# A change to a kernel

A Trainium2 kernel in raw Bass for eight cores. Each change is traced through the code before it is run; then its result is given, and at the end why.

## The inputs

From the reference program:

~~~python
D_MODEL = 1024
BATCH = 4
SEQ = 4096
DEPTH = 2
PLE_DIM = 256
POOL_WINDOWS = (2, 4, 8, 16)
N_POOL_GROUPS = 4
POOL_WIDTH = D_MODEL
POOL_GROUP_DIM = POOL_WIDTH // N_POOL_GROUPS
SGU_WIDTH = D_MODEL
SGU_CHUNK = 128
SGU_GROUPS = 8
SGU_GROUP_DIM = SGU_WIDTH // SGU_GROUPS
N_BRANCH = 2
IN_WIDTH = POOL_WIDTH + 2 * SGU_WIDTH + N_BRANCH * D_MODEL
D_FF = 4 * D_MODEL
EPS = 1e-6
kernel_name = "hybrid_pool_sgu_gated_block"
def setup_inputs(seed: int = 0) -> dict:
    key = jax.random.key(seed)
    ks = jax.random.split(key, 24)
    def nrm(k, shape, scale):
        return jax.random.normal(k, shape, jnp.float32) * scale
    def gain(k, shape):
        return 1.0 + 0.05 * jax.random.normal(k, shape, jnp.float32)
    L, D = DEPTH, D_MODEL
    return {
        "x": nrm(ks[0], (BATCH, SEQ, D), 1.0),
        "p": nrm(ks[1], (DEPTH, BATCH, SEQ, PLE_DIM), 1.0),
        "pre_mix_g": gain(ks[2], (L, D)),
        "w_in": nrm(ks[3], (L, D, IN_WIDTH), D ** -0.5),
        "b_in": nrm(ks[4], (L, IN_WIDTH), 0.02),
        "pool_w": nrm(ks[5], (L, N_POOL_GROUPS, POOL_GROUP_DIM, POOL_GROUP_DIM), POOL_GROUP_DIM ** -0.5),
        "pool_scale": gain(ks[6], (L, POOL_WIDTH)),
        "sgu_ln_g": gain(ks[7], (L, SGU_WIDTH)),
        "sgu_ln_b": nrm(ks[8], (L, SGU_WIDTH), 0.02),
        "sgu_w_s": nrm(ks[9], (L, SGU_GROUPS, SGU_CHUNK, SGU_CHUNK), SGU_CHUNK ** -0.5),
        "sgu_b_s": 1.0 + 0.1 * jax.random.normal(ks[10], (L, SGU_GROUPS, SGU_CHUNK), jnp.float32),
        "w_pa": nrm(ks[11], (L, POOL_WIDTH, D), POOL_WIDTH ** -0.5),
        "w_pb": nrm(ks[12], (L, SGU_WIDTH, D), SGU_WIDTH ** -0.5),
        "w_o": nrm(ks[13], (L, D, D), D ** -0.5),
        "post_mix_g": gain(ks[14], (L, D)),
        "pre_ffn_g": gain(ks[15], (L, D)),
        "w_ff1": nrm(ks[16], (L, D, D_FF), D ** -0.5),
        "w_ff2": nrm(ks[17], (L, D_FF, D), D_FF ** -0.5),
        "post_ffn_g": gain(ks[18], (L, D)),
        "w_ple_gate": nrm(ks[19], (L, D, D), D ** -0.5),
        "w_ple_proj": nrm(ks[20], (L, PLE_DIM, D), PLE_DIM ** -0.5),
        "post_ple_g": gain(ks[21], (L, D)),
    }
~~~

## The kernel

This version passes the check below. Parts that the changes do not touch are left out, as marked.

~~~python
import numpy as np
import concourse.bass as bass
import concourse.mybir as mybir
from contextlib import ExitStack
from concourse.bass_utils import run_bass_kernel_spmd
F32 = mybir.dt.float32
BF16 = mybir.dt.bfloat16
AF = mybir.ActivationFunctionType
ALU = mybir.AluOpType
D = 1024
L = 2
NCORES = 8
OWN = 2048
HALO = 128
NTOK = OWN + HALO
TT = 512
NTILE = 4
NPASS = NTILE // 2 * L
OWN0 = 32
COLS = OWN0 + TT
EPS = 1e-6
NBLK = 36
NCONST = L * 96 + 128 + 80
NWBUF = 4
BLK = 4096
# ... lines 26 to 31 stand in the diff
PRE, MIX, EPSN, FFO, PLE = range(5)
GRP = (1, 2, 4, 4, 1)
class Sig:
    def __init__(self, handle, per, step=1):
        self.h, self.step, self.n = handle, step, 0
        per = per if isinstance(per, (list, tuple)) else [per] * NPASS
# ... lines 38 to 40 left out
    def hit(self, p, i):
        self.n += 1
        assert self.n == self.base[p] + i + 1, (self.n, p, i)
        return self.h
# ... lines 45 to 47 left out
    def hit(self):
        self.n += 1
        return self.h
# ... lines 51 to 55 left out
    def wait_ge(self, sem, value):
        if self.seen.get(sem.name, 0) < value:
            self.seen[sem.name] = value
            self.e.wait_ge(sem, value)
# ... lines 60 to 65 left out
class Span:
    def __init__(self, p, s):
# ... lines 68 to 71 left out
        self.r = (16 if self.halo and self.l == 0 else OWN0, COLS)
        self.pr = (16 if self.halo else OWN0, COLS)
        self.n = self.r[1] - self.r[0]
        self.cbs, self.zcbs, self.pcbs = blocks(*self.r), blocks(*self.zr), blocks(*self.pr)
        self.early = self.st > 0 and self.l == 0
        self.last = self.l == L - 1
# ... lines 78 to 84 stand in the diff
class Stream:
    def __init__(self, sb, s):
        n = "AB"[s]
        self.s = s
        self.xoff = 16 if s == A else 32
        self.X = sb("X" + n, [128, 8, COLS - self.xoff], F32)
        self.off = [(0 if i in (0, 6) else 16) if s == A else 32 for i in range(7)]
        w5 = 8 * (COLS - self.off[5])
        both = sb("U56" + n, [128, w5 + 8 * (COLS - self.off[6])], BF16)
        self.U = [sb("U%d%s" % (i, n), [128, 8 * (COLS - self.off[i])], BF16)[:, :] for i in range(5)]
# ... lines 95 to 98 left out
    def u(self, i, c, a, b):
        w, o = COLS - self.off[i], self.off[i]
        return self.U[i][:, c * w + a - o: c * w + b - o]
    def flat(self, i, b0, n, dt=F32):
        ap = self.U[i][:, b0 // 2: b0 // 2 + n * (2 if dt == F32 else 1)]
        return ap.bitcast(F32) if dt == F32 else ap
    def f(self, units, c, a, b, nch=1):
        i, o = units[c // 4], self.off[units[c // 4]]
        ap = self.U[i].bitcast(F32).rearrange("p (c t) -> p c t", c=4)
        if nch == 1:
            return ap[:, c % 4, a - o: b - o]
        return ap[:, c % 4: c % 4 + nch, a - o: b - o]
    def x(self, c, a, b):
        return self.X[:, c, a - self.xoff: b - self.xoff]
# ... lines 113 to 125 left out
    def zslot(self, n):
        w = COLS - self.zoff
        return self.flat(6, n % self.zslots * w * 4, w)
def view(ap, cbl):
    return ap if len(cbl) == 1 else ap.rearrange("p (b w) -> p b w", b=2)
# ... lines 131 to 136 stand in the diff
    if j == MIX:
        return dc // 2
    return (4 if j == EPSN else 10) + 3 * (dc // 4) + dc % 4 - 1
def build_nc():
    nc = bass.Bass("TRN2", target_bir_lowering=False)
    xT = nc.dram_tensor("xT", [128, 8, NTOK], F32, kind="ExternalInput").ap()
    pT = nc.dram_tensor("pT", [L, 128, 2, NTOK], F32, kind="ExternalInput").ap()
    wst = nc.dram_tensor("wst", [L, NBLK, 128, BLK], F32, kind="ExternalInput").ap()
    cpack_d = nc.dram_tensor("cpack", [128, NCONST], F32, kind="ExternalInput").ap()
    bvbc_d = nc.dram_tensor("bvbc", [128, L * 1024], F32, kind="ExternalInput").ap()
    wsT_d = nc.dram_tensor("wsT", [128, L * 1024], F32, kind="ExternalInput").ap()
# ... lines 148 to 153 stand in the diff
        def sem(name):
            return es.enter_context(nc.semaphore(name))
        def sig(name, per):
            return Sig(sem(name), per)
# ... lines 158 to 166 stand in the diff
        CM = CPACK[:, L * 96:L * 96 + 128]
        PC = CPACK[:, L * 96 + 128:NCONST]
        ONEB = sb("ONEB", [128, 128], BF16)
        EPSC = sb("EPSC", [128, 1], F32)
        EPSD = sb("EPSD", [128, 1], F32)
        TMP = sb("TMP", [128, 3, 528], F32)
# ... lines 173 to 180 left out
        PS = es.enter_context(nc.psum_tensor("PS", [128, 8, 512], F32))
        S = (Stream(sb, A), Stream(sb, B))
# ... lines 183 to 187 left out
        WSF = S[A].flat(2, 0, 1024)
        WSLOW = S[A].flat(2, 6336, 1024, BF16)
        w_in = [Steps(sem("w%d" % i)) for i in range(NWBUF)]
        s_cst, s_xh, s_w0 = sem("cst"), sem("xh"), sem("w0first")
        s_x0 = [[sem("x0%s%d" % (n, d)) for d in range(4)] for n in "AB"]
        s_x1, s_out = [sem("x1A"), sem("x1B")], [sem("outA"), sem("outB")]
        s_early = [[sem("early%s%d" % (n, h)) for h in range(2)] for n in "AB"]
# ... lines 195 to 216 stand in the diff
        dHh, dNmr, dGh = sig("dHh", [9, 0, 0, 0]), sig("dNmr", 1), sig("dGh", [16, 0, 0, 0])
        dStep = Steps(sem("dStep"))
        def cv(l, vi, c):
            col = (l * 8 + vi) * 8 + c
            return CV[:, col:col + 1]
# ... lines 222 to 224 left out
        def ps(key, cbl):
            bks, w = tile[key], cbl[0][1]
            if len(bks) == 1:
# ... lines 228 to 233 stand in the diff
                if of is not None and j == first:
                    return of[B](p, 3)
            if j in (U1, Z1, GA1, GB1):
                return {U1: mU, Z1: mZ, GA1: mGA, GB1: mGB}[j][B](p, 7)
            if j == POOLW:
# ... lines 239 to 246 left out
        def tensor_program(e):
# ... lines 248 to 250 left out
            def banks(n, *ends):
                b = nxt[0] if nxt[0] + n <= 8 else 0
                nxt[0] = (b + n) % 8
                for bk in range(b, b + n):
                    for of in ring[bk]:
                        q.wait_ge(*of)
                    ring[bk] = ends
                return list(range(b, b + n))
            def block(p, j):
                i = BLOCK_AT[p, j]
                q.wait_ge(w_in[i % NWBUF].h, 16 * (i // NWBUF + 1))
                return i % NWBUF
# ... lines 263 to 280 left out
            def side(key, of, s, p, i0, b, rhs, ready, ends, cbl, between=None):
                per = 4 // len(cbl)
                for f0 in range(0, 4, per):
                    for fi in range(f0, f0 + per):
                        tile[key, s, p, i0 + fi] = banks(len(cbl), *ends(i0 + fi))
                    for k in range(8):
                        q.wait_ge(*ready(k))
                        for fi in range(f0, f0 + per):
                            for bk, (c0, w) in zip(tile[key, s, p, i0 + fi], cbl):
                                m = e.matmul(PS[:, bk, 0:w], WB[:, b, k * 512 + fi * 128: k * 512 + (fi + 1) * 128],
                                             rhs(k, c0, c0 + w), start=(k == 0), stop=(k == 7))
                            if k == 7:
# ... lines 293 to 298 stand in the diff
                end = {PRE: aRs[s](p, 0), MIX: aRs[s](p, 2), EPSN: dEp[s](p, 0), FFO: dEp[s](p, 2), PLE: aRs[s](p, 6)}[j]
                bks = tile["S%d" % j, s, p, 0] = banks(len(cbl), end)
                n = 8 // GRP[j]
                for c in range(n):
                    if GRP[j] == 1:
                        q.wait_ge(*aSq[s](p, 8 * j + c))
                    else:
                        q.wait_ge(*dSq[s](p, dsq(j, GRP[j] * (c + 1) - 1)))
                    for bk, (c0, w) in zip(bks, cbl):
                        m = e.matmul(PS[:, bk, 0:w], ONEB[:], S[s].u(1, c, c0, c0 + w), start=(c == 0), stop=(c == n - 1))
                m.then_inc(mS[s].hit(p, j), 1)
            def keep_warm(n):
                bk = banks(1)[0]
                for _ in range(n):
                    e.matmul(PS[:, bk, 0:128], ONEB[:], ONEB[:], start=True, stop=True)
            def mask_totals(p):
                q.wait_ge(*dWs(p, 2))
                for hh in range(2):
                    bk = banks(1, dMask(p, 4 * hh + 3))[0]
# ... lines 318 to 321 left out
            def halo_sums():
                q.wait_ge(*aHalo(0, 0))
                bk = banks(1, aHalo(0, 1))[0]
# ... lines 325 to 328 left out
            def halo_heads():
                q.wait_ge(*aN[A](0, 0))
                bk = banks(1, dGh(0, 14))[0]
# ... lines 332 to 336 left out
            def v_stage(s, p):
# ... lines 338 to 340 left out
                for c in g.chunks:
                    for half in range(2):
                        b = block(p, V0 + half)
                        i = 2 * (c - g.c0) + half
                        bk = banks(1, dVb[s](p, i))[0]
# ... lines 346 to 351 left out
            def sgu_head(s, p, h):
                for c in range(4):
                    q.wait_ge(*aN[s](p, c - SPAN[p][s].c0))
                bk = banks(1, dGa[s](p, h))[0]
                tile["SG", s, p, h] = [bk]
# ... lines 357 to 360 left out
            def fold(p):
                bp = block(p, POOLW)
                q.wait_ge(*dFold(p, 7))
                for half in range(2):
                    bw = block(p, PA0 + half)
                    for g in range(4):
                        for cc in range(2):
                            n = half * 4 + g
                            i = 2 * n + cc
                            bk = banks(1, aFold(p, n) if cc else dFold(p, 8 + n))[0]
# ... lines 371 to 399 left out
            for p in range(NPASS):
# ... lines 401 to 460 left out
                def o_ends(s, j):
                    def ends(i):
# ... lines 463 to 489 left out
                def ff2(s, j):
                    rows("F2", mF2, s, p, j, block(p, FF2 + j), lambda k, c0, c1: S[s].u(2 + k // 8, k % 8, c0, c1),
                         lambda k: dF[s](p, k), o_ends(s, FFO), SPAN[p][s].cbs, [0], 32, 128)
# ... lines 493 to 498 left out
                ff1(B, 2)
                ff1(A, 3, [0, 1])
                sums(B, p, EPSN)
# ... lines 502 to 513 stand in the diff
                    sums(A, p + 1, PRE)
                    mask_totals(p + 1)
            sums(B, NPASS - 1, PLE)
        def scalar_program(e):
            q = Waiter(e)
            def square(s, p, j, dc):
                g, T = SPAN[p][s], S[s]
                a, b = g.pr if j == PRE else g.r
                cbl = blocks(a, a + 1)
                if j == PRE:
                    src = T.x(dc, a, b)
                    if g.early:
                        src = T.f((5, 6), dc, a, b)
# ... lines 527 to 529 left out
                    else:
                        q.wait_ge(*dR[s](p - 1, 8 + dc))
                elif j == EPSN:
                    src = T.x(dc, a, b)
                    q.wait_ge(*dR[s](p, dc // 2))
# ... lines 535 to 540 stand in the diff
                    q.wait_ge(*(mO if j == MIX else mF2)[s](p, dc))
                if GRP[j] == 1:
                    out = T.u(1, dc, a, b)
                elif GRP[j] == 2:
                    out = T.part(2 + dc % 2, a, b)
                    if dc >= 2:
                        q.wait_ge(*dSq[s](p, dsq(j, dc - 1 - dc % 2)))
                else:
                    out = T.part(sq_parts(dc), a, b)
                    if dc >= 3:
                        q.wait_ge(*dSq[s](p, dsq(j, {3: 1, 4: 3, 5: 3, 6: 3, 7: 5}[dc])))
                e.activation(out=view(out, cbl), in_=src, func=AF.Square).then_inc(aSq[s].hit(p, 8 * j + dc), 1)
            def o_copy(s, p, j, oc):
                g = SPAN[p][s]
                q.wait_ge(*(mO if j == MIX else mF2)[s](p, oc))
# ... lines 556 to 561 stand in the diff
                    o_copy(s, p, j, oc)
            def rs_ln(s, p, j):
                g = SPAN[p][s]
# ... lines 565 to 567 left out
                if j == FFO:
                    q.wait_ge(*dEp[s](p, 2))
                    e.activation(out=rb, in_=rb, func=AF.Ln, scale=1.0).then_inc(aRs[s].hit(p, n), 1)
                else:
                    if j == PRE and g.early:
                        q.wait_ge(*dM[s](p - 1, 11))
                    q.wait_ge(*mS[s](p, j))
                    e.activation(out=view(rb, cbl), in_=ps(("S%d" % j, s, p, 0), cbl), func=AF.Ln, bias=EPSC[:, 0:1],
                                 scale=1.0 / D).then_inc(aRs[s].hit(p, n), 1)
# ... lines 577 to 582 left out
            def rsqrt(s, p, j):
                rs_ln(s, p, j)
                rs_exp(s, p, j)
# ... lines 586 to 590 left out
            def u(s, p, *every):
                for i in every:
                    in_chunk("U", mU, aU, AF.Gelu_apprx_tanh, 3, 8, s, p, i)
# ... lines 594 to 600 left out
            def z(s, p, *every):
                g, T = SPAN[p][s], S[s]
# ... lines 603 to 612 left out
            def v(s, p, *every):
                g = SPAN[p][s]
                for i in every:
                    c, half = i // 2 + g.c0, i % 2
# ... lines 617 to 629 left out
            def h_copy(s, p, *every):
                g = SPAN[p][s]
                for dc in every:
                    q.wait_ge(*dR[s](p, dc // 2))
                    e.activation(out=S[s].u(0, dc, *g.r), in_=S[s].x(dc, *g.r), func=AF.Identity,
                                 scale=cv(g.l, V_PREFFN, dc)).then_inc(aH[s].hit(p, dc), 1)
            def x_copy(s, p, *every):
                g = SPAN[p][s]
                for dc in every:
                    q.wait_ge(*dR[s](p, 4 + dc // 2))
                    e.activation(out=S[s].u(2, dc, *g.r), in_=S[s].x(dc, *g.r), func=AF.Copy).then_inc(aX[s].hit(p, dc), 1)
# ... lines 641 to 661 left out
            def squares(s, p, j, *every):
                for dc in every:
                    square(s, p, j, dc)
# ... lines 665 to 685 left out
            for p in range(NPASS):
# ... lines 687 to 798 left out
                squares(B, p, EPSN, 6)
                relu(B, p, 6)
                squares(B, p, EPSN, 7)
                relu(B, p, *range(7, 12))
                relu(A, p, *range(12, 24))
# ... lines 804 to 818 stand in the diff
                squares(A, p, PLE, 0)
                x_copy(B, p, 0)
                gate(A, p, 3)
                squares(A, p, PLE, 1)
                x_copy(B, p, 1, 2)
# ... lines 824 to 865 left out
        def vector_program(e):
            q = Waiter(e)
            def h_norm(s, p, *every):
                g, T = SPAN[p][s], S[s]
                a, b = g.pr
                for dc in every:
                    q.wait_ge(*aRs[s](p, 1))
                    src = T.f((5, 6), dc, a, b) if g.early else T.x(dc, a, b)
                    e.scalar_tensor_tensor(out=T.u(0, dc, a, b), in0=src, scalar=cv(g.l, V_PREMIX, dc), in1=T.rb(a, b),
                                           op0=ALU.mult, op1=ALU.mult).then_inc(dH[s].hit(p, dc), 1)
            def halo_norm():
                q.wait_ge(*aHalo(0, 2))
                for dc in range(8):
                    e.scalar_tensor_tensor(out=HH[:, dc, :], in0=XH[:, dc, :], scalar=cv(0, V_PREMIX, dc), in1=RBH,
                                           op0=ALU.mult, op1=ALU.mult).then_inc(dHh.hit(0, dc), 1)
                q.wait_ge(*dHh(0, 7))
                h3 = S[A].U[0].rearrange("p (c t) -> p c t", c=8)
                e.tensor_copy(out=h3[:, :, 0:16], in_=HH[:, :, 96:112]).then_inc(dHh.hit(0, 8), 1)
            def sgu_mask(p):
                w3 = WSF.rearrange("p (h t) -> p h t", h=8)
                q.wait_ge(*s_ws(p, 0))
# ... lines 887 to 896 stand in the diff
                    q.wait_ge(*mMask(p, h // 4))
                    sl = slice(h * 128, (h + 1) * 128)
                    e.scalar_tensor_tensor(out=BF[:, sl], in0=PS[:, tile["mask", A, p, h // 4][0], h % 4 * 128:h % 4 * 128 + 128],
                                           scalar=cv(p % L, V_LNB, h), in1=BF[:, sl], op0=ALU.mult,
                                           op1=ALU.add).then_inc(dMask.hit(p, h), 1)
            def pool(s, p, *every):
                g, T = SPAN[p][s], S[s]
# ... lines 904 to 906 left out
                for fc in every:
                    zt = T.zslot(8 * p + fc)
                    if not g.halo:
                        if fc >= 4:
                            c = 2 if (8 * p + fc) % T.zslots == 0 else 3
                            q.wait_ge(*aN[s](p, c - g.c0))
# ... lines 913 to 940 left out
            def v_bias(s, p, *every):
                g = SPAN[p][s]
                q.wait_ge(*s_bv(p, 0))
                for i in every:
                    c, half = i // 2 + g.c0, i % 2
# ... lines 946 to 951 left out
            def v_stats(s, p, *every):
                g = SPAN[p][s]
                for i in every:
                    c, half = i // 2 + g.c0, i % 2
# ... lines 956 to 983 left out
                                       in0=PS[:, tile["SG", s, p, h][0], :].rearrange("p (a t) -> p a t", a=4),
# ... lines 985 to 1015 left out
            def fold_copy(p, n):
                half, g = divmod(n, 4)
# ... lines 1018 to 1045 left out
            def o_copy(s, p, j, oc):
                g = SPAN[p][s]
                q.wait_ge(*aSq[s](p, 8 * j + oc))
                e.tensor_scalar(out=view(S[s].f(O_UNITS[j], oc, *g.r), g.cbs), in0=ps(("O" if j == MIX else "F2", s, p, oc), g.cbs),
                                scalar1=cv(g.l, O_GAIN[j], oc), scalar2=None, op0=ALU.mult).then_inc(
                    dO[s].hit(p, (0 if j == MIX else 4) + oc // 2), 1)
            def sq_add(s, p, j, *every):
                g, T = SPAN[p][s], S[s]
                for dc in every:
                    q.wait_ge(*aSq[s](p, 8 * j + dc))
                    if GRP[j] == 2:
                        s0, t, out = T.part(2, *g.r), T.part(3, *g.r), T.u(1, dc // 2, *g.r)
                    else:
                        s0, t = T.part(1, *g.r), T.part(sq_parts(dc), *g.r)
                        out = T.u(1, dc // 4, *g.r) if dc % 4 == 3 else s0
                        if dc % 4 > 1:
                            q.wait_ge(*dSq[s](p, dsq(j, dc - 1)))
                    e.tensor_tensor(out=out, in0=s0, in1=t, op=ALU.add).then_inc(dSq[s].hit(p, dsq(j, dc)), 1)
            def mul(s, p, j, d0):
                g, T = SPAN[p][s], S[s]
# ... lines 1066 to 1071 stand in the diff
                    q.wait_ge(*aO[s](p, n))
                    q.wait_ge(*aRs[s](p, 3 if j == MIX else 5))
                o = T.f(O_UNITS[j], d0, *g.r, 2)
                e.tensor_tensor(out=o, in0=o, in1=T.rb(*g.r).unsqueeze(1).broadcast_to([128, 2, g.n]), op=ALU.mult).then_inc(
                    dM[s].hit(p, {MIX: 0, FFO: 4, PLE: 8}[j] + d0 // 2), 1)
            def add(s, p, j, d0):
                g, T = SPAN[p][s], S[s]
                a, b = g.r
# ... lines 1080 to 1085 stand in the diff
            def add_ple(s, p, *every):
                g, T = SPAN[p][s], S[s]
                for dc in every:
                    q.wait_ge(*dM[s](p, 8 + dc // 2))
# ... lines 1090 to 1095 stand in the diff
                if n == 0:
                    q.wait_ge(*mS[s](p, EPSN))
                    e.tensor_scalar(out=view(rb, g.cbs), in0=ps(("S%d" % EPSN, s, p, 0), g.cbs), scalar1=1.0 / D, scalar2=EPS,
                                    op0=ALU.mult, op1=ALU.add).then_inc(dEp[s].hit(p, 0), 1)
                else:
                    q.wait_ge(*dEp[s](p, 0))
                    e.scalar_tensor_tensor(out=rb, in0=rb, scalar=EPS, in1=rb, op0=ALU.mult, op1=ALU.mult).then_inc(
                        dEp[s].hit(p, 1), 1)
            def ffn_mean(s, p):
                g = SPAN[p][s]
                rb = view(S[s].rb(*g.r), g.cbs)
                q.wait_ge(*dEp[s](p, 1))
                q.wait_ge(*mS[s](p, FFO))
                e.scalar_tensor_tensor(out=rb, in0=ps(("S%d" % FFO, s, p, 0), g.cbs), scalar=1.0 / D, in1=rb, op0=ALU.mult,
                                       op1=ALU.add).then_inc(dEp[s].hit(p, 2), 1)
# ... lines 1111 to 1130 left out
            for p in range(NPASS):
# ... lines 1132 to 1250 left out
                relu_sq(A, p, 13)
                ffn_eps(B, p, 1)
                relu_sq(A, p, *range(14, 24))
# ... lines 1254 to 1278 stand in the diff
                add(B, p, FFO, 0)
                gated(A, p, 0, 1)
                add(B, p, FFO, 2)
                mul(B, p, FFO, 4)
# ... lines 1283 to 1310 left out
        def gpsimd_program(e):
            q = Waiter(e)
            for i, (p, j) in enumerate(STREAM):
                b = i % NWBUF
                g = SPAN[p][A]
                if j == FF1 + 7:
                    for s in (A, B):
                        a = SPAN[p][s].r[0]
                        c0, n = HALO + SPAN[p][s].t * TT - (OWN0 - a), SPAN[p][s].n
                        q.wait_ge(*dT[B](p, 7))
                        e.dma_start(out=PB[s][:, :, 0:n], in_=pT[g.l, :, :, c0:c0 + n]).then_inc(s_p[s].hit(p, 0), 16)
                if i == 0:
                    q.wait_ge(s_x0[A][0], 16)
                    q.wait_ge(s_x0[A][1], 16)
                    e.dma_start(out=WB[:, 0, 0:2048], in_=wst[0, 0, :, 0:2048]).then_inc(s_w0, 16)
                    e.dma_start(out=WB[:, 0, 2048:BLK], in_=wst[0, 0, :, 2048:BLK]).then_inc(w_in[0].h, 16)
# ... lines 1327 to 1330 left out
                elif i < NWBUF:
                    q.wait_ge(s_xh, 16)
                else:
                    p0, j0 = STREAM[i - NWBUF]
# ... lines 1335 to 1343 stand in the diff
        def sync_program(e):
            q = Waiter(e)
            def x_early(s, t):
                c0 = HALO + t * TT
                q.wait_ge(*dR[s](1, 7))
                for h in range(2):
                    o = S[s].off[5 + h]
                    ap = S[s].U[5 + h].bitcast(F32).rearrange("p (c t) -> p c t", c=4)
                    e.dma_start(out=ap[:, :, OWN0 - o: COLS - o], in_=xT[:, 4 * h:4 * h + 4, c0:c0 + TT]).then_inc(
                        s_early[s][h], 16)
            def sgu_load(p):
                l = p % L
                if p:
# ... lines 1357 to 1364 stand in the diff
                    q.wait_ge(*dR[s](p, 8 + dc))
                    e.dma_start(out=outT[:, dc, t * TT:(t + 1) * TT], in_=S[s].x(dc, OWN0, COLS)).then_inc(s_out[s], 16)
            def x_next(s, t):
                T = S[s]
                q.wait_ge(s_out[s], 16 * 8)
                c0 = HALO + t * TT
                e.dma_start(out=T.X[:, :, OWN0 - T.xoff: COLS - T.xoff], in_=xT[:, :, c0:c0 + TT]).then_inc(s_x1[s], 16)
            for d in (0, 2):
                e.dma_start(out=S[A].X[:, 2 * d:2 * d + 2, :], in_=xT[:, 2 * d:2 * d + 2, HALO - 16:HALO + TT]).then_inc(
# ... lines 1374 to 1378 left out
            for d in range(4):
                e.dma_start(out=S[B].X[:, 2 * d:2 * d + 2, :], in_=xT[:, 2 * d:2 * d + 2, HALO + TT:HALO + 2 * TT]).then_inc(
# ... lines 1381 to 1385 left out
            for p in range(NPASS):
                if p < L:
                    for half in range(2):
# ... lines 1389 to 1394 stand in the diff
                    x_early(A, SPAN[p + 1][A].t)
                if more:
                    sgu_load(p + 1)
# ... lines 1398 to 1430 left out
def _build_wstream(inp):
    ws = np.zeros((L, NBLK, 128, BLK), np.float32)
    for l in range(L):
        w_in = inp["w_in"][l]
        order = [1024, 1536, 0, 2048, 2560, 3072, 512, 3584, 4096, 4608]
        for j, c0 in enumerate(order):
# ... lines 1437 to 1446 left out
        for half in range(2):
# ... lines 1448 to 1451 left out
def make_in_maps(inp):
    x, p = inp["x"], inp["p"]
    B, S, _ = x.shape
    wst = _build_wstream(inp)
# ... lines 1456 to 1464 left out
        for gi, c0 in enumerate((0, 1024, 3072, 4096)):
# ... lines 1466 to 1473 left out
        b, half = c // 2, c % 2
# ... lines 1475 to 1495 left out
    B, S, _ = inp["x"].shape
# ... lines 1497 to 1503 left out
        b, half = c // 2, c % 2
# ... lines 1505 to 1507 left out
~~~

## The check

Each version is built for the chip and then run in the instruction-level simulator with its race detector on. The run must end, and the outputs must be finite and agree with the reference within bounds. A version can fail by a data race, a semaphore race, a deadlock, NaN or inf, wrong values, a read of memory that it has not written, or a refusal by the build. The simulator fills memory that was never written with NaN and refuses most reads of bytes that still belong to an earlier tile.

## Change 1, to the kernel above

~~~diff
--- before.py
+++ after.py
@@ -26,6 +26,9 @@
 A, B = 0, 1
 (U0, U1, Z0, V0, V1, GA0, Z1, GA1, GB0, GB1, POOLW, PA0, PA1, PB0, PB1, O0, O1) = range(17)
 FF1, FF2, GATE0, PROJ, GATE1 = 17, 25, 33, 34, 35
+M2, M4, M5, M3, M1, M7, M6 = range(7)
+SLOT0 = NBLK
+SUMS_OF = {M2: 0, M5: 1, M1: 2, M7: 3, M6: 4}
 SHORT_BLKS = (POOLW, PROJ)
 V_PREMIX, V_POSTMIX, V_PREFFN, V_POSTFFN, V_POSTPLE, V_PSCALE, V_LNG, V_LNB = range(8)
 POOL_WINDOWS = (2, 4, 8, 16)
@@ -78,7 +81,11 @@
         self.c0 = -1 if self.halo and self.l == 0 else 0
         self.chunks = list(range(self.c0, 4))
 SPAN = [[Span(p, s) for s in (A, B)] for p in range(NPASS)]
-STREAM = [(p, j) for p in range(NPASS) for j in range(NBLK) if p < L or j != POOLW]
+def block_order(p):
+    if p < L:
+        return list(range(NBLK))
+    return [j for j in range(FF2) if j != POOLW] + [SLOT0 + n for n in range(14)] + list(range(GATE0, NBLK))
+STREAM = [(p, j) for p in range(NPASS) for j in block_order(p)]
 BLOCK_AT = {pj: i for i, pj in enumerate(STREAM)}
 FF1_ORDER = [(s, j * 4 + fi) for js in ((0, 1, 2), (3, 4, 5), (6, 7)) for s in (A, B) for j in js for fi in range(4)]
 FF1_AT = {si: n for n, si in enumerate(FF1_ORDER)}
@@ -131,6 +138,10 @@
 MIX_O, FFO_O, PLE_O = (2, 3), (6, 0), (3, 4)
 O_UNITS = {MIX: MIX_O, FFO: FFO_O, PLE: PLE_O}
 O_GAIN = {MIX: V_POSTMIX, FFO: V_POSTFFN}
+IN_ORDER = tuple(range(8))
+ODD_EVEN, EVEN_ODD = (1, 3, 5, 7, 0, 2, 4, 6), (0, 2, 4, 6, 1, 3, 5, 7)
+def ffo_chunk(s, p, n):
+    return (IN_ORDER if p < L else (ODD_EVEN, EVEN_ODD)[s])[n]
 def sq_parts(dc):
     return (1, 2, 3, 2)[dc % 4]
 def dsq(j, dc):
@@ -148,6 +159,7 @@
     bsbc_d = nc.dram_tensor("bsbc", [128, L * 1024], F32, kind="ExternalInput").ap()
     outT = nc.dram_tensor("outT", [128, 8, OWN], F32, kind="ExternalOutput").ap()
     wfold = nc.dram_tensor("wfold", [L, 2, 128, BLK], BF16, kind="Internal").ap()
+    wsum = nc.dram_tensor("wsum", [L, 5, 2, 128, BLK], BF16, kind="Internal").ap()
     with ExitStack() as es:
         def sb(name, shape, dt):
             return es.enter_context(nc.sbuf_tensor(name, shape, dt))
@@ -158,9 +170,10 @@
         def pair(name, per, per_a=None):
             return Sig(sem(name + "A"), per_a or per), Sig(sem(name + "B"), per)
         WB = sb("WB", [128, NWBUF, BLK], BF16)
-        BF = sb("BF", [128, 1024], F32)
-        WSB = sb("WSB", [128, 1024], BF16)
-        VB = sb("VB", [128, 1024], F32)
+        SG = sb("SG", [128, 2560], F32)
+        BF, VB = SG[:, 0:1024], SG[:, 1024:2048]
+        WSB = SG[:, 2048:2560].bitcast(BF16)
+        OB = SG[:, :].bitcast(BF16).rearrange("p (s c) -> p s c", s=5)
         CPACK = sb("CPACK", [128, NCONST], F32)
         CV = CPACK[:, 0:L * 64]
         BIN = CPACK[:, L * 64:L * 96]
@@ -195,22 +208,27 @@
         s_p = [Sig(sem("pA"), 1, 16), Sig(sem("pB"), 1, 16)]
         s_ws, s_bs, s_bv = (Sig(sem(n), 1, 16) for n in ("ws", "bs", "bv"))
         s_fold = [[sem("fold%d%d" % (l, h)) for h in range(2)] for l in range(L)]
+        s_sum = [sem("sumout%d" % l) for l in range(L)]
         v_halo = [10, 8, 8, 8]
         mU, mZ, mV = pair("mU", 8), pair("mZ", 8), pair("mV", 8, v_halo)
         mGA, mGB, mSG = pair("mGA", 8), pair("mGB", 8), pair("mSG", 8)
         mPA, mPB, mO = pair("mPA", 8), pair("mPB", 8), pair("mO", 8)
-        mF1, mF2, mG, mE = pair("mF1", 32), pair("mF2", 8), pair("mG", 8), pair("mE", 8)
-        mS = pair("mS", 5)
+        mF1, mF2, mG, mE = pair("mF1", 32), pair("mF2", [8, 8, 0, 0]), pair("mG", 8), pair("mE", 8)
+        mS, mW = pair("mS", 5), sig("mW", [0, 0, 28, 28])
         mMask, mFold, mHalo = sig("mMask", 2), sig("mFold", [16, 16, 0, 0]), sig("mHalo", [2, 0, 0, 0])
         aU, aZ, aV = pair("aU", 8), pair("aZ", 8), pair("aV", 8, v_halo)
         aGA, aGB, aN = pair("aGA", 8), pair("aGB", 8), pair("aN", 4, [5, 4, 4, 4])
-        aSq, aO, aR = pair("aSq", 40), pair("aO", 8), pair("aR", 32)
+        aSq, aO, aR = pair("aSq", 40), pair("aO", [8, 8, 4, 4]), pair("aR", 32)
+        aW = sig("aW", [0, 0, 16, 16])
         aH, aX, aG, aRs = pair("aH", 8), pair("aX", 8), pair("aG", 8), pair("aRs", 8)
         aVr, aFold, aHalo = sig("aVr", 2), sig("aFold", [8, 8, 0, 0]), sig("aHalo", [3, 0, 0, 0])
         dH, dP, dT = pair("dH", 8), pair("dP", 8), pair("dT", 8)
         dBn, dGa, dGb = pair("dBn", 4, [5, 4, 4, 4]), pair("dGa", 8), pair("dGb", 8)
         dPA, dPm, dPB = pair("dPA", 8), pair("dPm", 8), pair("dPB", 8)
-        dO, dSq, dF = pair("dO", 8), pair("dSq", 16), pair("dF", 32)
+        dO, dSq, dF = pair("dO", [8, 8, 4, 4]), pair("dSq", 16), pair("dF", 32)
+        dSum, dT4, dT3 = sig("dSum", [8, 8, 0, 0]), sig("dT4", [0, 0, 4, 4]), sig("dT3", [0, 0, 4, 4])
+        dT1, dT7, dT6 = (sig(n, [0, 0, 4, 4]) for n in ("dT1", "dT7", "dT6"))
+        dW = sig("dW", [0, 0, 32, 32])
         dM, dR, dE, dEp = pair("dM", 12), pair("dR", 16), pair("dE", 8), pair("dEp", 3)
         dInit, dVb = sig("dInit", [3, 0, 0, 0]), pair("dVb", 8, v_halo)
         dWs, dMask, dFold = sig("dWs", 3), sig("dMask", 8), sig("dFold", [16, 16, 0, 0])
@@ -228,6 +246,8 @@
                 return PS[:, bks[0], 0:w]
             return PS[:, bks[0]:bks[0] + 2, 0:w]
         def block_free(p, j):
+            if j >= SLOT0:
+                return mW(p, 2 * (j - SLOT0) + 1)
             if j in (V0, V1):
                 return mV[B](p, 7)
             for first, of in ((U0, mU), (Z0, mZ), (Z1, None), (GA0, mGA), (GA1, None), (GB0, mGB)):
@@ -293,6 +313,27 @@
                                 m.then_inc(of[s].hit(p, i0 + fi), 1)
                         if k == 1 and f0 == 0 and between is not None:
                             between()
+            def seven(p, i, rows4=range(4)):
+                for r in rows4:
+                    if i in (M2, M4, M5):
+                        ends = {M2: (aW(p, 2 * r + 1),), M4: (dW(p, r),), M5: (dW(p, 4 + r),)}[i]
+                    else:
+                        ends = (dW(p, {M3: 9 + 2 * r, M1: 17 + 2 * r, M7: 24 + r, M6: 28 + r}[i]),)
+                    b = block(p, SLOT0 + 2 * i + r // 2)
+                    bk = banks(1, *ends)[0]
+                    tile["W", A, p, 4 * i + r] = [bk]
+                    s, c0 = {M2: (A, 0), M4: (A, 16), M5: (B, 16), M3: (B, 0), M1: (A, 0), M7: (A, 16), M6: (B, 0)}[i]
+                    for k in range(16):
+                        if i == M2:
+                            q.wait_ge(*dF[A](p, k))
+                        elif i == M5:
+                            q.wait_ge(*dF[B](p, 16 + k))
+                        else:
+                            q.wait_ge(*{M4: dT4, M3: dT3, M1: dT1, M7: dT7, M6: dT6}[i](p, k // 4))
+                        at = (r % 2) * 2048 + k * 128
+                        m = e.matmul(PS[:, bk, :], WB[:, b, at:at + 128],
+                                     S[s].u(2 + (c0 + k) // 8, (c0 + k) % 8, OWN0, COLS), start=(k == 0), stop=(k == 15))
+                    m.then_inc(mW.hit(p, 4 * i + r), 1)
             def sums(s, p, j):
                 g = SPAN[p][s]
                 cbl = g.pcbs if j == PRE else g.cbs
@@ -502,12 +543,19 @@
                 ff1(A, 3, [2, 3])
                 for s, j in ((A, 4), (A, 5), (B, 3), (B, 4), (B, 5), (A, 6), (A, 7), (B, 6), (B, 7)):
                     ff1(s, j)
-                for s, j in ((A, 0), (A, 1), (B, 0), (B, 1), (A, 2), (A, 3), (A, 4), (B, 2), (B, 3), (B, 4),
-                             (A, 5), (A, 6), (A, 7), (B, 5)):
-                    ff2(s, j)
-                sums(A, p, FFO)
-                ff2(B, 6)
-                ff2(B, 7)
+                if p < L:
+                    for s, j in ((A, 0), (A, 1), (B, 0), (B, 1), (A, 2), (A, 3), (A, 4), (B, 2), (B, 3), (B, 4),
+                                 (A, 5), (A, 6), (A, 7), (B, 5)):
+                        ff2(s, j)
+                    sums(A, p, FFO)
+                    ff2(B, 6)
+                    ff2(B, 7)
+                else:
+                    for i in (M2, M4, M5, M3, M1, M7):
+                        seven(p, i)
+                    seven(p, M6, [0])
+                    sums(A, p, FFO)
+                    seven(p, M6, [1, 2, 3])
                 ple(A, p, lambda: sums(B, p, FFO))
                 ple(B, p, lambda: sums(A, p, PLE))
                 if p + 1 < NPASS:
@@ -535,6 +583,9 @@
                 elif j == PLE:
                     src = T.f(PLE_O, dc, a, b)
                     q.wait_ge(*dE[s](p, dc))
+                elif j == FFO and p >= L:
+                    src = T.f(FFO_O, ffo_chunk(s, p, dc), a, b)
+                    q.wait_ge(*dW(p, ((dc, 20 + dc), (8 + 2 * dc, 24 + dc))[s][dc // 4]))
                 else:
                     cbl = g.cbs
                     src = ps(("O" if j == MIX else "F2", s, p, dc), cbl)
@@ -556,6 +607,16 @@
                 e.activation(out=view(S[s].f(O_UNITS[j], oc, *g.r), g.cbs), in_=ps(("O" if j == MIX else "F2", s, p, oc), g.cbs),
                              func=AF.Identity, scale=cv(g.l, O_GAIN[j], oc)).then_inc(
                     aO[s].hit(p, (0 if j == MIX else 4) + oc // 2), 1)
+            def part_copy(p, i, r):
+                q.wait_ge(*mW(p, 4 * i + r))
+                src = ps(("W", A, p, 4 * i + r), [(0, TT)])
+                if i == M2:
+                    e.activation(out=S[A].f(FFO_O, 2 * r + 1, OWN0, COLS), in_=src, func=AF.Copy).then_inc(aW.hit(p, 2 * r), 1)
+                    e.activation(out=S[B].f(FFO_O, 2 * r + 1, OWN0, COLS), in_=src, func=AF.Copy, scale=-1.0).then_inc(
+                        aW.hit(p, 2 * r + 1), 1)
+                else:
+                    s, n = ((A, 8) if i == M4 else (B, 12))
+                    e.activation(out=S[s].f(FFO_O, 2 * r, OWN0, COLS), in_=src, func=AF.Copy).then_inc(aW.hit(p, n + r), 1)
             def o_chunk(s, p, j, oc):
                 square(s, p, j, oc)
                 if oc % 2:
@@ -804,15 +865,36 @@
                 relu(B, p, *range(12, 24))
                 relu(A, p, *range(24, 32))
                 relu(B, p, *range(24, 32))
-                for s, oc in ((A, 0), (A, 1), (B, 0), (B, 1), (A, 2), (A, 3), (A, 4), (B, 2), (B, 3), (B, 4),
-                              (A, 5), (A, 6), (A, 7)):
-                    o_chunk(s, p, FFO, oc)
-                rsqrt(A, p, FFO)
-                o_chunk(B, p, FFO, 5)
-                x_copy(A, p, 0, 1, 2, 3)
-                o_chunk(B, p, FFO, 6)
-                x_copy(A, p, 4, 5, 6, 7)
-                o_chunk(B, p, FFO, 7)
+                if p < L:
+                    for s, oc in ((A, 0), (A, 1), (B, 0), (B, 1), (A, 2), (A, 3), (A, 4), (B, 2), (B, 3), (B, 4),
+                                  (A, 5), (A, 6), (A, 7)):
+                        o_chunk(s, p, FFO, oc)
+                    rsqrt(A, p, FFO)
+                    o_chunk(B, p, FFO, 5)
+                    x_copy(A, p, 0, 1, 2, 3)
+                    o_chunk(B, p, FFO, 6)
+                    x_copy(A, p, 4, 5, 6, 7)
+                    o_chunk(B, p, FFO, 7)
+                else:
+                    for r in range(4):
+                        part_copy(p, M2, r)
+                    part_copy(p, M4, 0)
+                    for r in (1, 2, 3):
+                        part_copy(p, M4, r)
+                        squares(A, p, FFO, r - 1)
+                    squares(A, p, FFO, 3)
+                    for r in range(4):
+                        part_copy(p, M5, r)
+                    squares(B, p, FFO, 0, 1, 2, 3)
+                    squares(A, p, FFO, 4, 5, 6, 7)
+                    squares(B, p, FFO, 4)
+                    rsqrt(A, p, FFO)
+                    squares(B, p, FFO, 5)
+                    x_copy(A, p, 0, 1, 2)
+                    squares(B, p, FFO, 6)
+                    x_copy(A, p, 3, 4, 5)
+                    squares(B, p, FFO, 7)
+                    x_copy(A, p, 6, 7)
                 rsqrt(B, p, FFO)
                 sigmoid_table()
                 gate(A, p, 0, 1, 2)
@@ -887,10 +969,10 @@
                 e.tensor_tensor(out=w3, in0=w3, in1=CM.unsqueeze(1).broadcast_to([128, 8, 128]),
                                 op=ALU.mult).then_inc(dWs.hit(p, 0), 1)
                 q.wait_ge(*dWs(p, 0))
-                e.tensor_copy(out=WSB[:], in_=WSF).then_inc(dWs.hit(p, 1), 1)
+                e.tensor_copy(out=WSB, in_=WSF).then_inc(dWs.hit(p, 1), 1)
             def sgu_low(p):
                 q.wait_ge(*dWs(p, 1))
-                e.tensor_tensor(out=WSLOW, in0=WSF, in1=WSB[:], op=ALU.subtract).then_inc(dWs.hit(p, 2), 1)
+                e.tensor_tensor(out=WSLOW, in0=WSF, in1=WSB, op=ALU.subtract).then_inc(dWs.hit(p, 2), 1)
             def sgu_bias(p, *every):
                 q.wait_ge(*s_bs(p, 0))
                 for h in every:
@@ -1066,6 +1148,8 @@
                 if j == PLE:
                     q.wait_ge(*dE[s](p, d0 + 1))
                     q.wait_ge(*aRs[s](p, 7))
+                elif j == FFO and p >= L:
+                    q.wait_ge(*aRs[s](p, 5))
                 else:
                     n = (0 if j == MIX else 4) + d0 // 2
                     q.wait_ge(*dO[s](p, n))
@@ -1080,6 +1164,12 @@
                 if p == 2 and j == MIX:
                     q.wait_ge(s_x1[s], 16)
                 q.wait_ge(*dM[s](p, (0 if j == MIX else 4) + d0 // 2))
+                if j == FFO and p >= L:
+                    for dc in (d0, d0 + 1):
+                        m = e.scalar_tensor_tensor(out=T.x(dc, a, b), in0=T.f(FFO_O, dc, a, b), scalar=cv(g.l, V_POSTFFN, dc),
+                                                   in1=T.x(dc, a, b), op0=ALU.mult, op1=ALU.add)
+                    m.then_inc(dR[s].hit(p, 4 + d0 // 2), 1)
+                    return
                 xv = T.X[:, d0:d0 + 2, a - T.xoff: b - T.xoff]
                 e.tensor_tensor(out=xv, in0=xv, in1=T.f(O_UNITS[j], d0, a, b, 2), op=ALU.add).then_inc(
                     dR[s].hit(p, (0 if j == MIX else 4) + d0 // 2), 1)
@@ -1090,6 +1180,71 @@
                     xv = T.x(dc, *g.r)
                     e.scalar_tensor_tensor(out=xv, in0=T.f(PLE_O, dc, *g.r), scalar=cv(g.l, V_POSTPLE, dc), in1=xv,
                                            op0=ALU.mult, op1=ALU.add).then_inc(dR[s].hit(p, 8 + dc), 1)
+            def hidden(s, c0):
+                return S[s].U[2 + c0 // 8].rearrange("p (c t) -> p c t", c=8)[:, c0 % 8:c0 % 8 + 4, OWN0 - S[s].off[2]:COLS - S[s].off[2]]
+            def t4(p, n):
+                q.wait_ge(*dF[A](p, 16 + 4 * n + 3))
+                t = hidden(A, 16 + 4 * n)
+                e.tensor_tensor(out=t, in0=t, in1=hidden(A, 4 * n), op=ALU.subtract).then_inc(dT4.hit(p, n), 1)
+            def t3(p, n):
+                q.wait_ge(*dF[B](p, 16 + 4 * n + 3))
+                t = hidden(B, 4 * n)
+                e.tensor_tensor(out=t, in0=t, in1=hidden(B, 16 + 4 * n), op=ALU.subtract).then_inc(dT3.hit(p, n), 1)
+            def t1(p, n):
+                q.wait_ge(*mW(p, 4 * M2 + 3))
+                q.wait_ge(*dT4(p, n))
+                t = hidden(A, 4 * n)
+                e.tensor_tensor(out=t, in0=t, in1=hidden(B, 16 + 4 * n), op=ALU.add).then_inc(dT1.hit(p, n), 1)
+            def t7(p, n):
+                q.wait_ge(*mW(p, 4 * M4 + 3))
+                q.wait_ge(*dT1(p, n))
+                t = hidden(A, 16 + 4 * n)
+                e.tensor_tensor(out=t, in0=t, in1=hidden(A, 4 * n), op=ALU.add).then_inc(dT7.hit(p, n), 1)
+            def t6(p, n):
+                q.wait_ge(*mW(p, 4 * M3 + 3))
+                t = hidden(B, 4 * n)
+                e.tensor_tensor(out=t, in0=t, in1=hidden(A, 4 * n), op=ALU.add).then_inc(dT6.hit(p, n), 1)
+            def part_add(p, i, r):
+                q.wait_ge(*mW(p, 4 * i + r))
+                src = ps(("W", A, p, 4 * i + r), [(0, TT)])
+                a0, a1 = (S[A].f(FFO_O, 2 * r + h, OWN0, COLS) for h in range(2))
+                b0, b1 = (S[B].f(FFO_O, 2 * r + h, OWN0, COLS) for h in range(2))
+                if i == M4:
+                    q.wait_ge(*aW(p, 8 + r))
+                    e.tensor_tensor(out=a1, in0=a1, in1=src, op=ALU.add).then_inc(dW.hit(p, r), 1)
+                elif i == M5:
+                    q.wait_ge(*aW(p, 12 + r))
+                    e.tensor_tensor(out=a0, in0=a0, in1=src, op=ALU.subtract).then_inc(dW.hit(p, 4 + r), 1)
+                elif i == M3:
+                    q.wait_ge(*aW(p, 12 + r))
+                    e.tensor_tensor(out=b0, in0=b0, in1=src, op=ALU.add).then_inc(dW.hit(p, 8 + 2 * r), 1)
+                    e.tensor_tensor(out=b1, in0=b1, in1=src, op=ALU.add).then_inc(dW.hit(p, 9 + 2 * r), 1)
+                elif i == M1:
+                    q.wait_ge(*dW(p, 9 + 2 * r))
+                    e.tensor_tensor(out=a0, in0=a0, in1=src, op=ALU.add).then_inc(dW.hit(p, 16 + 2 * r), 1)
+                    e.tensor_tensor(out=b1, in0=b1, in1=src, op=ALU.add).then_inc(dW.hit(p, 17 + 2 * r), 1)
+                elif i == M7:
+                    q.wait_ge(*dW(p, 16 + 2 * r))
+                    e.tensor_tensor(out=a0, in0=a0, in1=src, op=ALU.add).then_inc(dW.hit(p, 24 + r), 1)
+                else:
+                    q.wait_ge(*dW(p, 17 + 2 * r))
+                    e.tensor_tensor(out=b1, in0=b1, in1=src, op=ALU.add).then_inc(dW.hit(p, 28 + r), 1)
+            def weight_sums(p, *every):
+                for n in every:
+                    r, at = n // 2, n % 2 * 1024
+                    if n:
+                        q.wait_ge(s_sum[p], 16 * n)
+                    for j in (FF2 + 2 * r, FF2 + 2 * r + 1):
+                        i = BLOCK_AT[p, j]
+                        q.wait_ge(w_in[i % NWBUF].h, 16 * (i // NWBUF + 1))
+                    u, v = (BLOCK_AT[p, FF2 + 2 * r + h] % NWBUF for h in range(2))
+                    a11, a12 = WB[:, u, at:at + 1024], WB[:, u, 2048 + at:3072 + at]
+                    a21, a22 = WB[:, v, at:at + 1024], WB[:, v, 2048 + at:3072 + at]
+                    e.tensor_tensor(out=OB[:, SUMS_OF[M2], :], in0=a21, in1=a22, op=ALU.add)
+                    e.tensor_tensor(out=OB[:, SUMS_OF[M5], :], in0=a11, in1=a12, op=ALU.add)
+                    e.tensor_tensor(out=OB[:, SUMS_OF[M1], :], in0=a11, in1=a22, op=ALU.add)
+                    e.tensor_tensor(out=OB[:, SUMS_OF[M7], :], in0=a12, in1=a22, op=ALU.subtract)
+                    e.tensor_tensor(out=OB[:, SUMS_OF[M6], :], in0=a21, in1=a11, op=ALU.subtract).then_inc(dSum.hit(p, n), 1)
             def ffn_eps(s, p, n):
                 g = SPAN[p][s]
                 rb = S[s].rb(*g.r)
@@ -1254,25 +1409,76 @@
                 relu_sq(B, p, *range(12, 24))
                 relu_sq(A, p, *range(24, 32))
                 relu_sq(B, p, *range(24, 32))
-                for s, oc in ((A, 0), (A, 1), (B, 0), (B, 1), (A, 2), (A, 3), (A, 4), (B, 2), (B, 3), (B, 4),
-                              (A, 5), (A, 6), (A, 7)):
-                    if oc % 2 == 0:
-                        o_copy(s, p, FFO, oc)
-                    if oc % 4:
-                        sq_add(s, p, FFO, oc)
-                ffn_mean(A, p)
-                mul(A, p, FFO, 0)
-                mul(A, p, FFO, 2)
-                add(A, p, FFO, 0)
-                sq_add(B, p, FFO, 5)
-                add(A, p, FFO, 2)
-                mul(A, p, FFO, 4)
-                mul(A, p, FFO, 6)
-                add(A, p, FFO, 4)
-                add(A, p, FFO, 6)
-                o_copy(B, p, FFO, 6)
-                sq_add(B, p, FFO, 6)
-                sq_add(B, p, FFO, 7)
+                if p < L:
+                    weight_sums(p, 0)
+                    ahead = {(A, 0): 1, (B, 0): 2, (B, 1): 3, (A, 4): 4, (B, 2): 5, (A, 5): 6, (A, 6): 7}
+                    for s, oc in ((A, 0), (A, 1), (B, 0), (B, 1), (A, 2), (A, 3), (A, 4), (B, 2), (B, 3), (B, 4),
+                                  (A, 5), (A, 6), (A, 7)):
+                        if oc % 2 == 0:
+                            o_copy(s, p, FFO, oc)
+                        if oc % 4:
+                            sq_add(s, p, FFO, oc)
+                        if (s, oc) in ahead:
+                            weight_sums(p, ahead[s, oc])
+                    ffn_mean(A, p)
+                    mul(A, p, FFO, 0)
+                    mul(A, p, FFO, 2)
+                    add(A, p, FFO, 0)
+                    sq_add(B, p, FFO, 5)
+                    add(A, p, FFO, 2)
+                    mul(A, p, FFO, 4)
+                    mul(A, p, FFO, 6)
+                    add(A, p, FFO, 4)
+                    add(A, p, FFO, 6)
+                    o_copy(B, p, FFO, 6)
+                    sq_add(B, p, FFO, 6)
+                    sq_add(B, p, FFO, 7)
+                else:
+                    for n in range(4):
+                        t4(p, n)
+                    for n in range(4):
+                        t3(p, n)
+                    for n in range(4):
+                        t1(p, n)
+                    for r in range(4):
+                        part_add(p, M4, r)
+                        if r > 1:
+                            sq_add(A, p, FFO, r - 1)
+                    for n in range(4):
+                        t7(p, n)
+                    sq_add(A, p, FFO, 3)
+                    for r in range(4):
+                        part_add(p, M5, r)
+                    for r in range(4):
+                        part_add(p, M3, r)
+                        if r > 1:
+                            sq_add(B, p, FFO, r - 1)
+                    for n in range(4):
+                        t6(p, n)
+                    sq_add(B, p, FFO, 3)
+                    for r in range(4):
+                        part_add(p, M1, r)
+                    for r in range(4):
+                        part_add(p, M7, r)
+                        if r > 1:
+                            sq_add(A, p, FFO, 4 + r - 1)
+                    sq_add(A, p, FFO, 7)
+                    part_add(p, M6, 0)
+                    ffn_mean(A, p)
+                    part_add(p, M6, 1)
+                    mul(A, p, FFO, 0)
+                    add(A, p, FFO, 0)
+                    sq_add(B, p, FFO, 5)
+                    mul(A, p, FFO, 2)
+                    add(A, p, FFO, 2)
+                    part_add(p, M6, 2)
+                    mul(A, p, FFO, 4)
+                    add(A, p, FFO, 4)
+                    sq_add(B, p, FFO, 6)
+                    mul(A, p, FFO, 6)
+                    add(A, p, FFO, 6)
+                    part_add(p, M6, 3)
+                    sq_add(B, p, FFO, 7)
                 ffn_mean(B, p)
                 mul(B, p, FFO, 0)
                 mul(B, p, FFO, 2)
@@ -1335,9 +1541,20 @@
                     q.wait_ge(*block_free(p0, j0))
                     if p0 < L and j0 in (PA0, PA1):
                         q.wait_ge(s_fold[p0][j0 - PA0], 16)
+                    if p0 < L and FF2 <= j0 < GATE0:
+                        q.wait_ge(*dSum(p0, 2 * ((j0 - FF2) // 2) + 1))
                 if p >= L and j in (PA0, PA1):
                     q.wait_ge(s_fold[g.l][j - PA0], 16)
                     e.dma_start(out=WB[:, b, :], in_=wfold[g.l, j - PA0]).then_inc(w_in[b].h, 16)
+                elif j >= SLOT0:
+                    i7, half = divmod(j - SLOT0, 2)
+                    if i7 in SUMS_OF:
+                        q.wait_ge(s_sum[g.l], 16 * 8)
+                        e.dma_start(out=WB[:, b, :], in_=wsum[g.l, SUMS_OF[i7], half]).then_inc(w_in[b].h, 16)
+                    else:
+                        f, at = FF2 + 4 * half + (i7 == M4), 2048 * (i7 == M4)
+                        e.dma_start(out=WB[:, b, :].rearrange("p (r c) -> p r c", r=2),
+                                    in_=wst[g.l, f:f + 3:2, :, at:at + 2048].rearrange("r p c -> p r c")).then_inc(w_in[b].h, 16)
                 else:
                     n = 2048 if j in SHORT_BLKS else BLK
                     e.dma_start(out=WB[:, b, 0:n], in_=wst[g.l, j, :, 0:n]).then_inc(w_in[b].h, 16)
@@ -1357,8 +1574,8 @@
                     q.wait_ge(*mG[A](p - 1, 7))
                     q.wait_ge(*dGa[B](p - 1, 7))
                 e.dma_start(out=WSF, in_=wsT_d[:, l * 1024:(l + 1) * 1024]).then_inc(s_ws.hit(p, 0), 16)
-                e.dma_start(out=BF[:], in_=bsbc_d[:, l * 1024:(l + 1) * 1024]).then_inc(s_bs.hit(p, 0), 16)
-                e.dma_start(out=VB[:], in_=bvbc_d[:, l * 1024:(l + 1) * 1024]).then_inc(s_bv.hit(p, 0), 16)
+                e.dma_start(out=BF, in_=bsbc_d[:, l * 1024:(l + 1) * 1024]).then_inc(s_bs.hit(p, 0), 16)
+                e.dma_start(out=VB, in_=bvbc_d[:, l * 1024:(l + 1) * 1024]).then_inc(s_bv.hit(p, 0), 16)
             def store(s, p):
                 t = SPAN[p][s].t
                 for dc in range(8):
@@ -1389,6 +1606,11 @@
                         q.wait_ge(*dFold(p, 8 + half * 4 + 3))
                         q.wait_ge(*aFold(p, half * 4 + 3))
                         e.dma_start(out=wfold[p, half], in_=WB[:, BLOCK_AT[p, PA0 + half] % NWBUF, :]).then_inc(s_fold[p][half], 16)
+                    for n in range(8):
+                        q.wait_ge(*dSum(p, n))
+                        at = n // 2 % 2 * 2048 + n % 2 * 1024
+                        e.dma_start(out=wsum[p, :, n // 4, :, at:at + 1024].rearrange("s p c -> p s c"), in_=OB).then_inc(s_sum[p], 16)
+                    q.wait_ge(s_sum[p], 16 * 8)
                 last = SPAN[p][A].last
                 more = p + 1 < NPASS
                 if last and more:
~~~

### Trace

1. Hunks in order.
 - Seven product names, SLOT0 = 36, SUMS_OF; STREAM for p >= 2 drops POOLW and puts 14 slots where FF2 stood.
 - ffo_chunk gives the order of squares for p >= L.
 - `wsum` is new DRAM; BF, VB and WSB become views of SG, and OB aliases all of SG.
 - Semaphores s_sum, mW, aW, dSum, dT*, dW are new; mF2, aO, dO shrink for p >= 2.
 - block_free, `seven` and the tensor order change.
 - ScalarE gains part_copy and new squares.
 - VectorE gains t4 to t6, part_add, weight_sums and a fused `add`.
 - The gpsimd queue gains slot loads and a dSum wait; the sync queue gains eight stores per pass of p < L and a final wait.

2. Space and counts. SG is 2560 fp32 = 10240 bytes; the three removed tensors held 4096 + 2048 + 4096 = 10240. No growth. OB is 5 x 1024 bf16 = 10240 bytes, exactly SG. Eleven new semaphores; the printed ones stay below the 256 on the core, of which some are reserved.

3. Is the algebra right? Let b11 and b21 be A's hidden chunks 0-15 and 16-31, b12 and b22 B's.
 - t4: b21-b11. t3: b12-b22. t1: b11+b22.
 - t7: (b21-b11)+(b11+b22) = b21+b22. t6: (b12-b22)+(b11+b22) = b11+b12.
 - Weights: M2 a21+a22, M5 a11+a12, M1 a11+a22, M7 a12-a22, M6 a21-a11.
 - Destinations: a1 = M2+M4; a0 = M4-M5+M1+M7; b0 = M5+M3; b1 = -M2+M3+M1+M6.
 These are Strassen's four results. The `scale=-1.0` copy gives -M2, since the Trainium skill (ScalarE: Activation LUTs) says ACTIVATE computes func(scale*in+bias).

4. Weight layout. Sum n has r = n//2. n=0 stores half 0, columns 0:1024; n=3 stores half 0, at 2048+1024 = 3072; n=7 stores half 1, at 3072. `seven` reads slot 2i + r//2 at `(r % 2) * 2048 + k * 128`: for r=3, half 1, 2048 onward. They agree. Direct loads: M4, half 1, f = 25+4+1 = 30, slice 30:33:2 gives blocks 30 and 32 (odd outputs 5, 7), columns 2048:4096, so a22. M3 takes 29 and 31, columns 0:2048, so a11. The casting DMA is on the gpsimd queue, as casts must be.

5. Can OB overwrite live BF, VB or WSB? WSB's tensor readers are mask_totals and the SGU heads; VectorE consumes the SGU product banks before FF2, though some of those lines are left out. BF and VB are read by VectorE itself, earlier, and it has since waited on dGa and, through aV, on dVb, which cover those reads. For the following pass, sync holds `q.wait_ge(s_sum[p], 16 * 8)` ahead of `sgu_load(p + 1)`, and the WSB write waits on s_ws behind that load. For p=2 and 3 no sum is written. Closed from both ends.

6. Only the fifth weight-sum instruction increments dSum. Does it cover the other four? The Trainium skill (PSUM page, engine vs sequencer instructions) calls VectorE's queue strict FIFO, with engine-attached updates firing on completion; the instructions stream through one pipe, so the fifth finishing after the four is the reading taken. The next sum waits `s_sum[p], 16 * n`, so one store at a time is in flight and its count is unambiguous.

7. Deadlock in p < L? Sum 0 needs FF2 blocks 0, 1; sums 2 and 3 need blocks 2, 3; all four fit in WB. Block 4 replaces block 0 after dSum(1), done after (A,0), and its matmul readers. Sum 4 follows (A,4) and needs block 5, behind block 1: dSum(1) and B1, both earlier. Sum 6 follows (A,5) and needs blocks 6, 7: dSum(3) after (B,1), and B2, B3, earlier in tensor order. Sum 7 frees blocks 6, 7 for GATE1 and the next pass. The stores need only dSum and sync's printed fold waits. No cycle.

8. Slots and banks in p >= L. Slot n frees at `mW(p, 2 * (j - SLOT0) + 1)`: slot 0 at mW 1, slot 13 at mW 27, the last user each time. Bank ends: M2 after both copies (2r+1); M4 and M5 after the VectorE add, which itself waits ScalarE's copy (8+r, 12+r), so no two engines share the bank; M3 at 9+2r and M1 at 17+2r are second reads; M7 24+r, M6 28+r. hit() order: mW 0..27, aW 0..15, dW 0..31, each in program order.

9. In-place hidden updates.
 - t4 writes A 16-31, which M2 does not read.
 - t1 overwrites b11 after `mW(p, 4 * M2 + 3)`.
 - t7 overwrites M4's operand after mW 7, and t6 M3's after mW 15.
 - t6 reads t1's result, whose dT1 t7 has waited for.
 - M5 reads untouched b22, under dF[B](16+k).
 - x_copy(A) later writes U2, which M1 and t6 read; it waits dR, whose chain runs through the M1 adds and t6.

10. Output units U6 and U0. Chunks 5 and 7 land in U0, the ff1 operand; part_copy waits mW, and every ff1 precedes `seven` on the in-order tensor queue. U6's earlier users lie in left-out lines. Accumulations: M5's add to a0 waits aW(12+r), past aW(8+r); M1 waits dW(9+2r), past dW(4+r); M7 waits dW(16+2r); M6 waits dW(17+2r). Each reads a finished value.

11. Squares. A, dc=0 waits dW 0, chunk 1, final after M4; dc=7 waits dW 27, chunk 6, after M7. B, dc=3 waits dW 14, chunk 6; dc=7 waits dW 31, chunk 7. mul waits only aRs 5, but that follows ffn_mean, the sums, every sq_add, every square and hence those dW values. Gain: the squares see unscaled values as before, and `add` multiplies by V_POSTFFN once.

12. Deadlock in p >= L, by interleaving.
 - ScalarE's square A0 follows copy M4 1, waits dW 0, which needs only aW 8.
 - VectorE's sq_add(A,1) after add 2 needs square 1, issued after copy M4 2.
 - Square 3 waits sq_add 1.
 - B squares 0-3 interleave with M3 adds likewise.
 - At the end, square B6 follows x_copy(A,2), needing dR 5: add(A,2) precedes part_add(M6,2). Square B7 follows x_copy(A,5), needing dR 6: add(A,4) precedes sq_add(B,6).
 - sums(A) sits after M6 row 0 and needs no later M6 row. sums(B) inside ple(A) needs x_copy 0 and 1, already issued.
 It drains.

13. Rounding: hidden and weight sums are rounded to bf16 once or twice more, raising FF2's error a few times in the second token half, ahead of a norm and residual. The bounds are not printed; this is the residual doubt for wrong values, along with left-out waits on dO, aO or mF2.

14. Weighing: no printed line breaks. The riskiest new access is OB over BF, VB and WSB; `q.wait_ge(s_sum[p], 16 * 8)` before sgu_load closes its far side. The forecast is a pass, with rounding the chief alternative.

Verdict before the run: it passes the check (chance of passing: 80 in 100).

### Result

The version passed the check. It also gave the right result on a Trainium2 chip.

## Why change 1 passed

A near version failed with a data race:

~~~text
PsumBankConflict: PSUM bank conflict (core 0): DVE READ(PS) and the earlier Activation READ(PS) both use PSUM bank 1, partitions 0-31, and nothing orders them: the earlier instruction is Activation instruction #900 and engine DVE is only synchronized with Activation instructions through #892.
Prior Instruction I-14623 : ACT Activation out=[dt.float32@U56A_set+2144:[[4288, 128], [1, 512]]] in=[dt.float32@PS_set+512:[[4096, 128], [1, 512]], 0, 1, 0] func=ActivationFunctionType.Copy  update:S[aW]++1
[cut]
~~~

From that version to this one:

~~~diff
--- before.py
+++ after.py
@@ -317,5 +317,5 @@
                 for r in rows4:
                     if i in (M2, M4, M5):
-                        ends = {M2: (aW(p, 2 * r + 1),), M4: (aW(p, 8 + r), dW(p, r)), M5: (aW(p, 12 + r), dW(p, 4 + r))}[i]
+                        ends = {M2: (aW(p, 2 * r + 1),), M4: (dW(p, r),), M5: (dW(p, 4 + r),)}[i]
                     else:
                         ends = (dW(p, {M3: 9 + 2 * r, M1: 17 + 2 * r, M7: 24 + r, M6: 28 + r}[i]),)
@@ -1211,8 +1211,8 @@
                 b0, b1 = (S[B].f(FFO_O, 2 * r + h, OWN0, COLS) for h in range(2))
                 if i == M4:
-                    q.wait_ge(*aW(p, 2 * r))
+                    q.wait_ge(*aW(p, 8 + r))
                     e.tensor_tensor(out=a1, in0=a1, in1=src, op=ALU.add).then_inc(dW.hit(p, r), 1)
                 elif i == M5:
-                    q.wait_ge(*aW(p, 8 + r))
+                    q.wait_ge(*aW(p, 12 + r))
                     e.tensor_tensor(out=a0, in0=a0, in1=src, op=ALU.subtract).then_inc(dW.hit(p, 4 + r), 1)
                 elif i == M3:
~~~

The place easiest to break is the double read of a product's PSUM bank. For M4 and M5, ScalarE copies the bank to an output unit and VectorE then adds the same bank to another chunk. `part_add` keeps them apart with `q.wait_ge(*aW(p, 8 + r))` for M4 and `q.wait_ge(*aW(p, 12 + r))` for M5: those counts are the copies of that same product, by `n = ((A, 8) if i == M4 else (B, 12))`. Each wait therefore means the Activation read has finished.

The near version waited `aW(p, 2 * r)` and `aW(p, 8 + r)`, the copies of the preceding product. Those cover the old contents of the output chunk but not the copy reading the bank now. The message shows this: an Activation Copy reading bank 1 and incrementing aW, with DVE's read of that bank ordered only through an earlier Activation instruction. The output, U56A at offset 2144, is A's chunk 0 in U6, which of the products only M4's row 0 copies to; M2's copies go to odd chunks and M5's to B. That copy increments aW to its ninth count, and the near version's wait for row 0 was on the first, eight Activation instructions earlier, as #900 and #892 are. The rule, in the message and the PSUM page, is that two engines may not access one bank and quadrant together, reads against reads included.

Because VectorE now follows the copy, the single bank end `(dW(p, r),)` also covers ScalarE's read, so dropping the aW end is sound.

The trace in hindsight. The forecast was right. Step 8 decided it: VectorE's add "itself waits ScalarE's copy (8+r, 12+r), so no two engines share the bank", exactly the ordering the near version lacked. Step 14 ranked OB over the SG views as riskiest instead.

The "Eleven new semaphores" of step 2 holds on a recount: the diff adds s_sum (2), mW, aW, dSum, dT4, dT3, dT1, dT7, dT6 and dW, which is 2 + 9 = 11. No step of the trace is shown false by the printed lines.

Step 6 took completion of the first four sums from a reading of the pipe; steps 5, 10 and 13 leaned on left-out lines or unprinted bounds. The pass settles the rounding doubt of step 13 for this check, and the correct chip result supports it there.

To carry over. When a second engine is made to read a PSUM bank and quadrant that another engine also reads, check that its wait covers the other engine's read of that same bank, not merely the write that last prepared the destination.
